# A change to a kernel

A Trainium2 kernel in raw Bass. Each change is traced through the code before it is run; then its result is given, and at the end why.

## The inputs

From the reference program:

~~~python
D_MODEL = 1024
BATCH = 1
SEQ = 256
DEPTH = 1
HEAD_DIM = 64
BLK = 128
NEG_INF = -1e30
SWA_WINDOW = 128
A_Q_HEADS = 4
A_KV_HEADS = 2
A_GROUP = A_Q_HEADS // A_KV_HEADS
A_COLS = (A_Q_HEADS + 2 * A_KV_HEADS) * HEAD_DIM
DILATED_PAIRS = ((128, 1), (512, 4), (2048, 16))
B_N_GROUPS = len(DILATED_PAIRS)
B_HEADS_PER_GROUP = 4
B_HEADS = B_N_GROUPS * B_HEADS_PER_GROUP
B_COLS = 3 * B_HEADS * HEAD_DIM
SEQ_ALIGN = BLK * max(d for _, d in DILATED_PAIRS)
C_HEADS = 8
C_NOPE = 64
C_ROPE = 32
C_V = 64
Q_LORA = 256
KV_LORA = 128
ROPE_THETA = 10000.0
C_COLS = Q_LORA + KV_LORA + C_ROPE
N_IN = A_COLS + B_COLS + C_COLS
D_MIX = A_Q_HEADS * HEAD_DIM + B_HEADS_PER_GROUP * HEAD_DIM + C_HEADS * C_V
N_BUCKETS = 32
MAX_DISTANCE = 2048
N_BIAS_HEADS = A_Q_HEADS + B_HEADS
N_GROUPS = 4
EXPERTS_PER_GROUP = 8
N_EXPERTS = N_GROUPS * EXPERTS_PER_GROUP
TOP_K = 2
D_EXPERT = 256
ROW_BLK = 256
DEEPNORM_ALPHA = (2 * DEPTH) ** 0.25
DEEPNORM_BETA = (8 * DEPTH) ** -0.25
def setup_inputs(seed=0):
    out = dict(first_inputs(seed))
    for name, value in second_inputs(seed + 1).items():
        if name != "x":
            out[name + "_2"] = value
    return out
def setup_inputs(seed=0):
    import zlib
    import numpy as np
    out = dict(_drawn_inputs(seed))
    spreads = {}
    factors = {'sinks': 7.357,
     'rel_bias': 2.99,
     'mla_q_norm': 4.641,
     'b_route_group': 4.45,
     'gqa_q_norm_2': 8.0,
     'gqa_k_norm_2': 8.0,
     'mem_norm_2': 8.0,
     'diff_lambda_2': 2.882,
     'diff_subln_2': 8.0,
     'b_route_expert': 2.982}
    for name, (base, spread) in spreads.items():
        noise = np.random.default_rng([zlib.crc32(name.encode()), seed]).standard_normal(out[name].shape)
        drawn = base * np.exp(spread * noise) if base else spread * noise
        out[name] = __import__('jax').numpy.asarray(drawn.astype(out[name].dtype))
    for name, factor in factors.items():
        out[name] = (out[name] * factor).astype(out[name].dtype)
    return out
~~~

## The kernel

This version passes the check below. Parts that the changes do not touch are left out, as marked.

~~~python
import math
from contextlib import ExitStack
import numpy as np
import concourse.bass as bass
from concourse import mybir
F32 = mybir.dt.float32
BF16 = mybir.dt.bfloat16
F32R = mybir.dt.float32r
I32 = mybir.dt.int32
ALU = mybir.AluOpType
ACT = mybir.ActivationFunctionType
X = mybir.AxisListType.X
P = 128
T = 256
D = 1024
KC = D // P
COLS = 256
SLOT = KC * COLS
RING = 12
NEG = -1.0e30
LOW = -3.0e38
HD = 64
A_HEADS, B_HEADS, B_GROUPS, C_HEADS = 4, 4, 3, 8
# ... lines 24 to 27 left out
A_COLS, B_COLS = 512, 2304
N_BUCKETS = 32
BIAS_HEADS = A_HEADS + B_HEADS * B_GROUPS
VALS = 3 * P - 1
GROUPS, PER_GROUP = 4, 8
EXPERTS = GROUPS * PER_GROUP
# ... lines 34 to 36 left out
AT_ONCE = 4
PLACES = P // AT_ONCE
BUNCHES = EXPERTS // AT_ONCE
ROUNDS = T // PLACES
ABSENT = -1024.0
LAYERS = 2
# ... lines 43 to 50 left out
CONST = {}
_at = 0
# ... lines 53 to 56 left out
def constants():
# ... lines 58 to 92 left out
    for g, dil in enumerate(DILATIONS):
        at = A_HEADS + g * B_HEADS
        seen[at:at + B_HEADS] = (dist >= 0) & (dist % dil == 0) & (dist // dil <= P)
    return {"const_table": np.ascontiguousarray(table, dtype=f), "const_bucket": of_bucket,
# ... lines 97 to 120 stand in the diff
    return 16 * sum(PIECES.get(ITEMS[m], 1) for m in range(n + 1) if slot_of(m) == slot_of(n))
TAKEN_BY_DVE = ("bias", "xt2", "y1", "logit", "logitT", "rank", "swap")
Y_ORDER = ((0, 0), (0, 1), (1, 0), (1, 1), (2, 0), (3, 0), (2, 1), (3, 1))
def schedule():
    turns = []
    jobs = [("xt", k) for k in range(4)] + [("bias",), ("cnat", 0), ("cnat", 1), ("vec",)]
# ... lines 127 to 129 left out
    jobs += [("tile1", 10)] + [("cqt", k) for k in range(4)] + [("tile1", 11)]
    turns.append((jobs, None))
    fill = [("bv", 0, 0), ("bv", 0, 1)]
    for g in range(1, B_GROUPS):
        fill += [("tile1", 4 + 2 * g), ("tile1", 5 + 2 * g), ("tile1", 10 + 2 * g), ("tile1", 11 + 2 * g),
# ... lines 135 to 153 stand in the diff
                jobs.append(("swap", l, n - 1))
        turns.append((jobs, None))
        steps = ([("D", l, h) for h in range(D_HEADS)] + [("G", l, h) for h in range(G_HEADS)]
                 + [("M", l, h) for h in range(M_HEADS)])
        tiles = [[6, 7], [8, 15], [16, 12], [13], [14], [17, 9], [18], [20], [19], [10], [22], [21], [23], [11], [], []]
        before, behind = ([[] for _ in range(len(steps) + 2)] for _ in range(2))
# ... lines 160 to 175 left out
JOBS = [job for jobs, _ in TURNS for job in jobs]
JOB = {job: n for n, job in enumerate(JOBS)}
BY_DVE = [job[0] in TAKEN_BY_DVE for job in JOBS]
def taken(n):
    return sum(BY_DVE[m] == BY_DVE[n] for m in range(n + 1))
STEPS = [s for _, s in TURNS if isinstance(s, tuple)]
STEP = {s: n for n, s in enumerate(STEPS)}
S_JOBS = {"A": 1, "B": 3, "C": 1, "D": 2, "G": 1, "M": 1}
T_JOBS = {"A": 1, "B": 3, "C": 1, "D": 1, "G": 1, "M": 1}
def s_first(step):
    return sum(S_JOBS[s[0]] for s in STEPS[:step])
# ... lines 187 to 192 left out
    for n, (kind, l, h) in enumerate(STEPS):
# ... lines 194 to 199 left out
OUT_OF = {n: g for g, steps in enumerate(OUTS) for n in steps}
LAST_OUT_1 = OUT_OF[STEP[("B", 0, B_HEADS - 1)]] + 1
# ... lines 202 to 206 left out
    kind = job[0]
# ... lines 208 to 216 left out
    if kind in ("mk", "mv"):
# ... lines 218 to 224 left out
for _n, _job in enumerate(JOBS):
    for _name in item_of(_job):
        LAST_JOB[_name] = _n
UNITS = 6
A_Q_TILES = (("tile1", 0), ("tile1", 1))
OF_TILES, OF_ITEMS = ("tile1", "tile2"), ("bv", "y1", "y2")
SPLITS = []
# ... lines 232 to 235 left out
SPLIT = {what: n for n, what in enumerate(SPLITS)}
UNIT_OWNER = [n for n, what in enumerate(SPLITS) for _ in range(1 if what[0] in OF_TILES else 2)]
def units_before(split):
    return UNIT_OWNER.index(split)
def users(split):
    what = SPLITS[split]
    return [JOB[what]] if what[0] in OF_TILES else [JOB[what + (tt,)] for tt in range(2)]
def freed_by(split):
    before = [UNIT_OWNER[u - UNITS] for u, owner in enumerate(UNIT_OWNER) if owner == split and u >= UNITS]
    return max((max(users(b)) for b in before), default=-1)
# ... lines 246 to 248 left out
OPENING = [SPLIT[("tile1", 0)]] + [SPLIT[("tile2", l, 0)] for l in range(LAYERS)]
AT_EXPERTS = range(OPENING[1], OPENING[1] + 3)
SPLIT_AT = {}
_at = 0
for _n in range(len(SPLITS)):
    _phase = max(p for p in range(len(OPENING)) if OPENING[p] <= _n)
    _ahead = _n - OPENING[_phase]
    if _ahead >= 3:
        _at = max(_at, users(_n - 3)[0])
# ... lines 258 to 265 stand in the diff
X_PARTS = [[(ALL, slice(4 * half, 4 * half + 4), ALL) for half in range(2)]] + [
    [(ALL, slice(4 * half, 4 * half + 4), slice(P * tt, P * tt + P)) for tt in range(2) for half in range(2)]] * LAYERS
def x_part(phase, part):
    return sum(len(parts) for parts in X_PARTS[:phase]) + part + 1
MIX_PARTS = [[(4, 8), (0, 3), (3, 4)]] + [[(0, 7), (7, 8)]] * LAYERS
# ... lines 271 to 274 left out
def build(nc, ins, out):
    ctx = ExitStack()
    with ctx:
        def sb(name, shape, dt=F32):
            return ctx.enter_context(nc.sbuf_tensor(name, shape, dt))
        def sem(name):
            return ctx.enter_context(nc.semaphore(name))
        with nc.sbuf_tensor("slots_before", [P, MIXERS_RING * SLOT], F32), \
                nc.sbuf_tensor("w_high", [P, UNITS * SLOT // 2], F32R) as w_high, \
# ... lines 284 to 288 left out
        ring = sb("ring", [P, RING * SLOT])
        xT = sb("xT", [P, KC * T])
        mixT = sb("mixT", [P, KC * T])
        const = sb("const", [P, N_CONST])
        x_nat = sb("x_nat", [P, 2 * D])
        tiles = sb("tiles", [P, TILES2 * T])
        v_nat = sb("v_nat", [P, 2048])
        q_c = sb("q_c", [P, C_HEADS * T])
        k_c = sb("k_c", [P, C_HEADS * T])
        v_c = sb("v_c", [P, 1024])
        bias = sb("bias", [P, BIAS_HEADS * T])
        probs = sb("probs", [P, 2 * 1152])
        probsT = sb("probsT", [P, 4 * 512])
        vecs = sb("vecs", [P, 41])
# ... lines 303 to 311 left out
        def bank(n):
            return psum[:, n, :]
# ... lines 314 to 316 left out
        ident, swap, headsum, before = c_("ident"), c_("swap"), c_("headsum"), c_("before")
# ... lines 318 to 329 left out
        def raw_of(n):
            what, s = SPLITS[n], slots[:, slot_of(item_split(n))]
# ... lines 332 to 348 left out
        vec_rows = q_c[:, 1024:1024 + P]
        c_nat = mixT[:, 0:2 * C_COLS].rearrange("p (t n) -> p t n", t=2)
        c_qT = mixT[:, 832:832 + 512].rearrange("p (k t) -> p k t", k=2)
        c_kvT = mixT[:, 1344:1600]
        rope_t = mixT[:, 1600:2048]
# ... lines 354 to 376 stand in the diff
        xn2 = probs[:, 0:2048].rearrange("p (t d) -> p t d", t=2)
        x4 = x_nat[:, :].rearrange("p (t k q) -> p t k q", t=2, k=KC)
# ... lines 379 to 390 left out
        mem_sq, mem_rs = col(2), col(2)
# ... lines 392 to 394 left out
        lam_p = v_nat[:, 1024:1280]
        sub_g = col(2)
        stats4 = ln_stats.rearrange("p (t c s) -> p t c s", t=2, c=2)
        mv3 = ln_mv.rearrange("p (t s) -> p t s", t=2)
# ... lines 399 to 405 stand in the diff
            return q_c[:, T * m:T * m + T]
        def exp_tile(n):
            m = GATE_TILES.index(n)
            return k_c[:, T * m:T * m + T]
# ... lines 410 to 420 left out
        chosen, gates, rank = rcol(64), rcol(64), rcol(64)
# ... lines 422 to 430 left out
        loaded = [sem(f"loaded{s}") for s in range(EXPERT_RING)]
        x_in, const_in, vec_in, small_in = sem("x_in"), sem("const_in"), sem("vec_in"), sem("small_in")
        const_rest_in = sem("const_rest_in")
        ln1_in, ln2_in, post_in = sem("ln1_in"), sem("ln2_in"), sem("post_in")
        table_in, bias_out, bias_in, mem_in = sem("table_in"), sem("bias_out"), sem("bias_in"), sem("mem_in")
        bias_b_in = sem("bias_b_in")
        p_ready = sem("p_ready")
        p_act, p_dve = sem("p_act"), sem("p_dve")
        setup = sem("setup")
        c_sums, c_rstd, c_scaled = sem("c_sums"), sem("c_rstd"), sem("c_scaled")
        qc_roped, kc_roped = sem("qc_roped"), sem("kc_roped")
        scores, maxed, exped = sem("scores"), sem("maxed"), sem("exped")
# ... lines 443 to 448 stand in the diff
        placed, gathered_ready, gathered_out = sem("placed"), sem("gathered_ready"), sem("gathered_out")
        back_ready, back_out = sem("back_ready"), sem("back_out")
        gu_half = sem("gu_half")
        gu_ready, gate_exped, hidden_done = sem("gu_ready"), sem("gate_exped"), sem("hidden_done")
        hT_ready, hT_out = sem("hT_ready"), sem("hT_out")
        y_ready, y0_out, y1_out, summed = sem("y_ready"), sem("y0_out"), sem("y1_out"), sem("summed")
        more_in, more_down_in, more_used = sem("more_in"), sem("more_down_in"), sem("more_used")
        moe_done = sem("moe_done")
        x_scaled = sem("x_scaled")
        y_sum, y_rstd, x_done = sem("y_sum"), sem("y_rstd"), sem("x_done")
        lam_sum, lam_exp = sem("lam_sum"), sem("lam_exp")
        sigmoid = sem("sigmoid")
        roped, squared, gate_silu, gated = sem("roped"), sem("squared"), sem("gate_silu"), sem("gated")
        o_squared, sub_done, k_copied = sem("o_squared"), sem("sub_done"), sem("k_copied")
        router_in, latent_in = sem("router_in"), sem("latent_in")
        highs, lows = sem("highs"), sem("lows")
        x_highs, x_lows, mix_highs, mix_lows = sem("x_highs"), sem("x_lows"), sem("mix_highs"), sem("mix_lows")
        act_chain, dve_chain, moe_chain = sem("act_chain"), sem("dve_chain"), sem("moe_chain")
        stored = sem("stored")
# ... lines 468 to 478 left out
        def _(sp):
            def source(name):
                w_in, w_out = ins["w_in"][0], ins["w_out"][0]
# ... lines 482 to 491 left out
                if name[:2] == "b_":
                    at = A_COLS + 768 * "qkv".index(name[2]) + 256 * int(name[3])
# ... lines 494 to 497 left out
                if name[:4] == "mem_":
                    at = 256 * "kv".index(name[4])
# ... lines 500 to 505 left out
            def load(n):
                name, s = ITEMS[n], slot_of(n)
                src = source(name)
                sp.dma_start(slots[:, s, :, 0:src.shape[2]], src).then_inc(loaded[s], 16)
            def used_up(n):
                if n in LAST_SPLIT:
# ... lines 512 to 546 stand in the diff
                e = b * AT_ONCE + j % AT_ONCE
                to = expert_slot(n)
                if j < GATE_UP:
                    half = j // AT_ONCE
                    for m, name in enumerate(("w_expert_gate", "w_expert_up")):
                        w = ins[name][0, e].rearrange("(p k) n -> p k n", p=P)
                        sp.dma_start(to[:, SLOT // 2 * m:SLOT // 2 * m + SLOT // 2].rearrange("p (k n) -> p k n", n=DE),
                                     w[:, 4 * half:4 * half + 4, :]).then_inc(loaded[slot_of(n)], 16)
                else:
                    sp.dma_start(to, ins["w_expert_down"][0, e].rearrange("(p k) n -> p (k n)", p=P)
                                 ).then_inc(loaded[slot_of(n)], 16)
            sp.dma_start(ident, ins["const_table"][:, 0:P]).then_inc(const_in, 16)
            sp.dma_start(x2, ins["x"][0].rearrange("(t p) d -> p t d", p=P)).then_inc(x_in, 16)
            for n in range(FIRST_EXPERT):
# ... lines 561 to 563 left out
                if n == 2:
                    sp.dma_start(const[:, P:N_CONST], ins["const_table"][:, P:N_CONST]).then_inc(const_rest_in, 16)
                    sp.wait_ge(p_dve, taken(JOB[("bias",)]))
                    sp.dma_start(bias_dram, bias_sb).then_inc(bias_out, 16)
                if n == 3:
# ... lines 569 to 575 stand in the diff
                load_expert(n)
            sp.wait_ge(routed, 1)
            some = sp.value_load(flags[0:1, 112:113], min_val=0, max_val=1)
            with sp.If(some):
                with sp.Fori(0, ROUNDS - 1) as r:
                    with sp.Fori(0, BUNCHES) as g:
                        flag = sp.value_load(flags[0:1, bass.ds(r * BUNCHES + g, 1)], min_val=0, max_val=1)
                        with sp.If(flag):
                            n = sp.value_load(flags[0:1, bass.ds(r * BUNCHES + g + 56, 1)], min_val=0, max_val=55)
                            sp.wait_ge(y_ready, n * 2 + 2 * BUNCHES)
# ... lines 586 to 608 left out
        def _(pool):
            def small_loads():
# ... lines 611 to 616 left out
                for at, name in ((35, "diff_subln_2"), (37, "gqa_q_norm_2"), (39, "gqa_k_norm_2")):
                    for j in range(2):
                        pool.dma_start(vec_rows[at:at + 2, HD * j:HD * j + HD], ins[name]).then_inc(vec_in, 16)
                pool.dma_start(sink, ins["sinks"][0].partition_broadcast(P)).then_inc(small_in, 16)
                pool.dma_start(route_b[0:GROUPS, :], ins["b_route_group"].rearrange("o g -> g o")).then_inc(small_in, 16)
                pool.dma_start(route_b[GROUPS:GROUPS + EXPERTS, :],
                               ins["b_route_expert"].rearrange("o g e -> (g e) o")).then_inc(small_in, 16)
# ... lines 624 to 626 left out
            pool.dma_start(router[:, :, 0:GROUPS],
                           ins["w_route_group"][0].rearrange("(k p) n -> p k n", p=P)).then_inc(router_in, 16)
            for g in range(GROUPS):
                pool.dma_start(router[:, :, GROUPS + PER_GROUP * g:GROUPS + PER_GROUP * (g + 1)],
                               ins["w_route_expert"][0, g].rearrange("(k p) n -> p k n", p=P)).then_inc(router_in, 16)
            pool.wait_ge(bias_out, 16)
# ... lines 633 to 644 stand in the diff
        @block.tensor
        def _(pe):
            def arrived(name):
                pe.wait_ge(loaded[slot_of(ITEM[name])], all_loaded(ITEM[name]))
# ... lines 649 to 675 left out
            def from_act(job):
                pe.wait_ge(p_act, taken(JOB[job]))
# ... lines 678 to 685 left out
            def turn4(dst, src4, k):
                for c in range(2):
                    for tt in range(2):
                        mm = pe.transpose(dst[:, c * T + tt * P:c * T + tt * P + P], src4[:, tt, 2 * k + c, :], ident)
                return mm
            def run(job, j):
# ... lines 692 to 761 left out
                            mm = pe.transpose(dst[0:C_QK, T * m + P * tt:T * m + P * tt + P],
                                              qc_nat[:, tt, C_QK * h:C_QK * h + C_QK], ident)
                elif kind == "bv":
# ... lines 765 to 776 stand in the diff
                                       start=(k == 0), stop=(k == KC - 1))
                elif kind == "mv":
                    l, tt = job[1:]
                    mm = natural(dst[:, 0:256], memT[l], tt, slot(f"mem_v{l}"), 0, 256)
# ... lines 781 to 908 left out
            def run_turn(step):
# ... lines 910 to 912 left out
                for m in range(T_JOBS[kind]):
# ... lines 914 to 917 left out
                    if kind in "AC":
                        at = [0, P, 2 * P]
                    elif kind == "B":
                        at = [P * m, 3 * P + T * m, 3 * P + T * m + P]
                    else:
                        at = [0, T, P, T + P]
# ... lines 924 to 996 left out
            def gate_up(b):
                for half in range(2):
                    pe.wait_ge(gathered_out, 2 * b + half + 1)
                    items = [bunch_item(b, AT_ONCE * half + e) for e in range(AT_ONCE)]
                    for n in items:
                        pe.wait_ge(loaded[slot_of(n)], all_loaded(n))
# ... lines 1003 to 1008 left out
                    if half == 0:
                        mm.then_inc(gu_half, 1)
                mm.then_inc(gu_ready, 1)
            def down(b):
                items = [bunch_item(b, GATE_UP + e) for e in range(AT_ONCE)]
                for n in items:
                    pe.wait_ge(loaded[slot_of(n)], all_loaded(n))
                for half in range(2):
                    for k in range(2):
                        for e, n in enumerate(items):
                            a = D * k + 512 * half
                            mm = pe.matmul(bank((7, 5)[half])[PLACES * e:PLACES * e + PLACES, :],
# ... lines 1021 to 1026 stand in the diff
                gather()
                pe.wait_ge(gathered_out, 2 * i + 2)
                for e in range(AT_ONCE):
# ... lines 1030 to 1037 left out
                mm.then_inc(gu_ready, 1)
# ... lines 1039 to 1042 left out
                for e in range(AT_ONCE):
                    pe.wait_ge(more_down_in, n * (16 * AT_ONCE) + 16 * (e + 1))
                    for half in range(2):
# ... lines 1046 to 1050 left out
                        if e == AT_ONCE - 1:
                            mm.then_inc(y_ready, 1)
                    if e < AT_ONCE - 1:
                        mm.then_inc(more_used, 1)
                pe.wait_ge(y0_out, i + 1)
# ... lines 1056 to 1062 stand in the diff
                gather()
                for b in range(BUNCHES):
                    gate_up(b)
                    if b == 0:
                        for m in range(4):
                            pe.matmul(bank(m), diagonal[:, P * (m // 2):P * (m // 2) + P],
# ... lines 1069 to 1074 stand in the diff
                        pe.wait_ge(routed, 1)
                        some = pe.value_load(flags[0:1, 112:113], min_val=0, max_val=1)
                    pe.wait_ge(hidden_done, b + 1)
                    turn_hidden(bank(6))
                    pe.wait_ge(hT_out, b + 1)
# ... lines 1080 to 1088 stand in the diff
                            flag = pe.value_load(flags[0:1, bass.ds(r * BUNCHES + g, 1)], min_val=0, max_val=1)
                            with pe.If(flag):
                                n = pe.value_load(flags[0:1, bass.ds(r * BUNCHES + g + 56, 1)], min_val=0, max_val=55)
# ... lines 1092 to 1121 left out
        def _(act):
            chain = [0]
            def link(ins_):
                chain[0] += 1
                ins_.then_inc(act_chain, 1)
                act.wait_ge(act_chain, chain[0])
# ... lines 1128 to 1131 left out
            def take(job, j):
# ... lines 1133 to 1149 left out
                elif kind == "ct":
                    for c in range(2):
                        op = act.activation(c_qT[:, c, :], src[:, T * c:T * c + T], ACT.Copy,
                                            scale=vecs[:, 32 + c:33 + c])
# ... lines 1154 to 1167 left out
                elif kind == "cqt":
                    k = job[1]
                    op = act.activation(qc3[0:C_QK, 2 * k:2 * k + 2, :],
                                        src[0:C_QK, :].rearrange("p (c t) -> p c t", c=2), ACT.Copy)
# ... lines 1172 to 1184 stand in the diff
                elif kind == "mv":
                    l, tt = job[1:]
                    op = act.activation(mem_v[:, l, tt, :], src[:, 0:256], ACT.Copy)
                elif kind == "tile2":
                    l, n = job[1:]
                    if 12 <= n <= 15:
                        act.activation(sq_tile(n), src[:, 0:T], ACT.Square).then_inc(squared, 1)
                        at = (37 if n < 15 else 39) + l
# ... lines 1193 to 1217 left out
            def exps(step):
# ... lines 1219 to 1248 left out
                else:
                    s = bank(b0 % 3)
                    for tt in range(2):
                        op = act.activation(pr[:, T * tt:T * tt + T], s[:, T * tt:T * tt + T], ACT.Exp,
                                            bias=n_[:, tt:tt + 1], scale=HD ** -0.5, accum_out=s_[:, tt:tt + 1])
# ... lines 1254 to 1277 left out
            def start_layer(l, tt):
                if l == 0:
                    act.wait_ge(ln_done, 2 + tt + 1)
                else:
                    act.wait_ge(x_done, 2 * (l - 1) + tt + 1)
                link(act.activation(xn2[:, tt, :], x2[:, tt, :], ACT.Square, accum_out=x_sq[:, tt:tt + 1]))
                link(inverse_root(x_rs[:, tt:tt + 1], x_sq[:, tt:tt + 1], 1.0 / D, eps6))
                act.activation(diagonal[:, P * tt:P * tt + P], ident, ACT.Copy, scale=x_rs[:, tt:tt + 1]
                               ).then_inc(x_scaled, 1)
            def high(n):
# ... lines 1288 to 1291 left out
                act.activation(split_like_raw(n)[0], raw_of(n), ACT.Copy).then_inc(highs, 1)
            def x_high(phase, part):
                if phase == 0:
                    act.wait_ge(p_act, taken(JOB[("xt", 3)]))
                else:
                    act.wait_ge(p_dve, taken(JOB[("xt2", phase - 1, part // 2, part % 2)]))
                own = X_PARTS[phase][part]
                act.activation(a_high3[own], (xT3 if phase else xT_1)[own], ACT.Copy).then_inc(x_highs, 1)
            def mix_high(phase, part):
                if part == 0:
                    act.wait_ge(p_ready, max(users(SPLIT[("y1", 0) if phase == 0 else ("y2", phase - 1, 0)] - 1)) + 1)
                    if phase:
                        act.wait_ge(gated, D_HEADS // 2 * phase)
                act.wait_ge(o_out, OUT_OF[STEP[MIX_LAST[phase][part]]] + 1)
                own = slice(*MIX_PARTS[phase][part])
                act.activation(a_high3[:, own, :], mix3[:, own, :], ACT.Copy).then_inc(mix_highs, 1)
            def memory():
                act.wait_ge(mem_sum, 1)
                link(inverse_root(mem_rs, mem_sq))
# ... lines 1311 to 1316 stand in the diff
                               ).then_inc(gathered_out, 1)
            def gate_exp(i):
                act.wait_ge(gu_ready, i + 1)
                act.activation(gate_e, bank(6)[:, 0:DE], ACT.Exp, scale=-1.0).then_inc(gate_exped, 1)
            def hidden_out(i, src):
                act.wait_ge(hT_ready, i + 1)
                act.activation(hiddenT, src[:, 0:256].rearrange("p (k s) -> p k s", k=2), ACT.Copy).then_inc(hT_out, 1)
            def y_half(i):
                act.wait_ge(y_ready, 2 * i + 1)
                act.activation(y_e[:, 0:512], bank(7), ACT.Copy).then_inc(y0_out, 1)
# ... lines 1327 to 1333 left out
            def experts():
                for half in range(2):
                    gathered_part(0, half, gathered2[0])
                for b in range(BUNCHES):
                    gate_exp(b)
                    if b + 1 < BUNCHES:
                        for half in range(2):
                            gathered_part(b + 1, half, gathered2[(b + 1) % 2])
                    hidden_out(b, bank(6))
# ... lines 1343 to 1348 stand in the diff
                    with act.Fori(0, ROUNDS - 1) as r:
                        with act.Fori(0, BUNCHES) as g:
                            flag = act.value_load(flags[0:1, bass.ds(r * BUNCHES + g, 1)], min_val=0, max_val=1)
# ... lines 1352 to 1357 stand in the diff
                    layer_stats(1, tt)
            j = step = drained = 0
            gates_due = []
            for jobs, what in TURNS:
                if what in STEP:
                    step = STEP[what]
# ... lines 1364 to 1381 stand in the diff
                    if job == ("tile1", 0):
                        act.wait_ge(c_sums, 1)
                        inverse_root(c_rs, c_sq).then_inc(c_rstd, 1)
                    if not BY_DVE[j]:
# ... lines 1386 to 1389 left out
                        if job[0] == "y2" and job[2] == 3:
                            l, tt = job[1], job[3]
                            act.wait_ge(y_sum, 2 * l + tt + 1)
                            inverse_root(y_rs[:, tt:tt + 1], y_ms[:, tt:tt + 1], 1.0 / D, eps6).then_inc(y_rstd, 1)
# ... lines 1394 to 1433 left out
        def _(dve):
            chain = [0]
            def link(ins_):
                chain[0] += 1
                ins_.then_inc(dve_chain, 1)
                dve.wait_ge(dve_chain, chain[0])
# ... lines 1440 to 1455 left out
            def rms(dst, src, n, junk, eps):
                link(dve.tensor_tensor_reduce(out=junk, in0=src, in1=src, scale=1.0, scalar=0.0,
                                              op0=ALU.mult, op1=ALU.add, accum_out=dst))
                return dve.tensor_scalar(dst, dst, 1.0 / n, eps, ALU.mult, ALU.add)
# ... lines 1460 to 1727 left out
            def places(g, r, then):
# ... lines 1729 to 1731 left out
                else:
                    rk, gt = (a[:, :, bass.ds(g * AT_ONCE, AT_ONCE)] for a in (rank3, gates3))
                    at = CONST["places"][0] + PLACES
# ... lines 1735 to 1756 left out
            def more_bunch(n, g, r):
                i = n + BUNCHES
                at = [0]
                def mlink(ins_):
                    at[0] += 1
                    ins_.then_inc(moe_chain, 1)
                    dve.wait_ge(moe_chain, n * LINKS + at[0])
# ... lines 1764 to 1768 left out
            def experts():
# ... lines 1770 to 1773 left out
                for b in range(BUNCHES):
                    hidden_of(b, link)
                    if b + 1 < BUNCHES:
                        back_copy(b + 1, backs[(b + 1) % 2])
# ... lines 1778 to 1783 stand in the diff
                        with dve.Fori(0, BUNCHES) as g:
                            flag = dve.value_load(flags[0:1, bass.ds(r * BUNCHES + g, 1)], min_val=0, max_val=1)
                            with dve.If(flag):
                                n = dve.value_load(flags[0:1, bass.ds(r * BUNCHES + g + 56, 1)], min_val=0, max_val=55)
# ... lines 1788 to 1848 left out
            for jobs, what in TURNS:
# ... lines 1850 to 1874 left out
                for job in jobs:
# ... lines 1876 to 1891 left out
                    if BY_DVE[j]:
                        take(job, j)
# ... lines 1894 to 1903 stand in the diff
                        dve.wait_ge(p_dve, taken(j))
                        moments(job[2], x_half)
                        centred(0, job[2], ln1_in, x_half)
# ... lines 1907 to 1964 left out
~~~

## The check

Each version is built for the chip and then run in the instruction-level simulator with its race detector on. The run must end, and the outputs must be finite and agree with the reference within bounds. A version can fail by a data race, a semaphore race, a deadlock, NaN or inf, wrong values, a read of memory that it has not written, or a refusal by the build. The simulator fills memory that was never written with NaN and refuses most reads of bytes that still belong to an earlier tile.

## Change 1, to the kernel above

~~~diff
--- before.py
+++ after.py
@@ -97,24 +97,34 @@
             "const_unseen": np.where(seen, 0.0, NEG).astype(f)}
 ITEMS = (["c_q", "c_kv", "a_q", "a_kv"]
          + [f"b_{x}{g}" for g in range(B_GROUPS) for x in "qkv"]
-         + ["mem_k0", "mem_k1"] + [f"w_out{s}" for s in range(4)] + ["mem_v1", "mem_v0"])
+         + [f"w_out{s}" for s in range(4)])
 FIRST_EXPERT = len(ITEMS)
 ITEMS += [f"bunch{b}_{k}" for b in range(BUNCHES) for k in range(3 * AT_ONCE)]
 LOAD_ORDER2 = [0, 1, 2, 3, 4, 7, 8, 6, 9, 10, 5, 11]
 for _l in range(LAYERS):
-    ITEMS += [f"in{_l}_{n}" for n in LOAD_ORDER2] + [f"out{_l}_{s}" for s in range(4)]
+    ITEMS += [f"mem_k{_l}", f"mem_v{_l}"] + [f"in{_l}_{n}" for n in LOAD_ORDER2] + [f"out{_l}_{s}" for s in range(4)]
 ITEM = {name: n for n, name in enumerate(ITEMS)}
-EXPERT_SLOTS = (12, 13, 1, 2, 3, 5, 6, 7, 8, 9, 10, 11, 14, 0, 15, 4, 16)
-EXPERT_RING = len(EXPERT_SLOTS)
+BIAS_LOW, BIAS_HIGH, PROBS_T, MIX_T, X_T, K_C, TILES_MID = range(RING, RING + 7)
+FIRST_SLOTS = (K_C, TILES_MID, BIAS_HIGH, BIAS_LOW, PROBS_T, 2, 3, 4, 0, 1, 6, 9, 7, 10, 5, 8, 11, MIX_T, X_T)
+ONCE = (TILES_MID, BIAS_HIGH, BIAS_LOW)
+EXPERT_RING = len(FIRST_SLOTS)
 PER_BUNCH = 12
+def expert_slots():
+    at = list(FIRST_SLOTS)
+    for i in range(PER_BUNCH * BUNCHES):
+        if at[i] not in ONCE:
+            at.append(at[i])
+    return at[:PER_BUNCH * BUNCHES]
+EXPERT_SLOTS = expert_slots()
 GATE_UP = 8
 FIRST2 = FIRST_EXPERT + PER_BUNCH * BUNCHES
 MIXERS_RING = 5
+MEM_AT = 3
 PIECES = {f"bunch{b}_{k}": 2 for b in range(BUNCHES) for k in range(GATE_UP)}
 def slot_of(n):
     if n < FIRST_EXPERT:
         return n % MIXERS_RING
-    return EXPERT_SLOTS[(n - FIRST_EXPERT) % EXPERT_RING] if n < FIRST2 else (n - FIRST2) % MIXERS_RING
+    return EXPERT_SLOTS[n - FIRST_EXPERT] if n < FIRST2 else (n - FIRST2) % MIXERS_RING
 def bunch_item(b, j):
     return FIRST_EXPERT + PER_BUNCH * b + j
 def all_loaded(n):
@@ -135,19 +145,17 @@
                  ("bv", g, 0), ("bv", g, 1)]
     steps = [("A", 0, h) for h in range(A_HEADS)] + [("C", 0, h) for h in range(C_HEADS)]
     for n, s in enumerate(steps):
-        turns.append((fill[n * len(fill) // 12:(n + 1) * len(fill) // 12], s))
-    turns[-1][0].extend([("mt", 0), ("mt", 1)])
-    of_b = [[("mt", 2), ("mt", 3)], [("mk", 0, 0)], [("mk", 0, 1), ("mk", 1, 0)], [("mk", 1, 1)]]
+        turns.append((fill[n:n + 1], s))
     for h in range(B_HEADS):
-        turns.append((of_b[h], ("B", 0, h)))
+        turns.append((fill[12 + h:13 + h], ("B", 0, h)))
     turns += [([], None), ([], None)]
     jobs = [("y1", s, tt) for s, tt in Y_ORDER]
-    jobs += [("mv", 0, 0), ("mv", 0, 1)]
-    jobs += [("x1t", k) for k in range(4)] + [("logit",), ("logitT",), ("mv", 1, 0), ("mv", 1, 1), ("rank",)]
+    jobs += [("x1t", k) for k in range(4)] + [("logit",), ("logitT",), ("rank",)]
     turns.append((jobs, None))
     turns.append(([], "experts"))
     for l in range(LAYERS):
-        jobs = [("xt2", l, tt, half) for tt in range(2) for half in range(2)]
+        jobs = [("mk", l, 0), ("mk", l, 1), ("xt2", l, 0, 0), ("xt2", l, 0, 1), ("mv", l, 0),
+                ("xt2", l, 1, 0), ("xt2", l, 1, 1), ("mv", l, 1)]
         for n in range(6):
             jobs.append(("tile2", l, n))
             if n >= 1:
@@ -258,8 +266,6 @@
     elif _phase == 0 or _ahead == 2:
         _at = max(_at, users(OPENING[_phase])[0] + _ahead - 2)
     _at = max(_at, freed_by(_n) + 1)
-    if SPLITS[_n] == ("y1", 2):
-        _at = max(_at, JOB[("mk", 0, 0)])
     if _n not in AT_EXPERTS:
         SPLIT_AT.setdefault(_at, []).append(_n)
 ALL = slice(None)
@@ -354,23 +360,24 @@
         qc_nat = probs[:, 0:1536].rearrange("p (t n) -> p t n", t=2)
         w_uq = bias[:, 1024:2560].rearrange("p (k n) -> p k n", k=2)
         w_ukv = bias[:, 2560:3584]
-        mem_nat = tiles[:, 4096:6144].rearrange("p (t d) -> p t d", t=2)
-        mem4 = tiles[:, 4096:6144].rearrange("p (t k q) -> p t k q", t=2, k=KC)
-        memT = [a[:, :].rearrange("p (k t) -> p k t", k=KC) for a in (xT, k_c)]
+        mem_nat = tiles[:, 2048:4096].rearrange("p (t d) -> p t d", t=2)
+        mem4 = tiles[:, 2048:4096].rearrange("p (t k q) -> p t k q", t=2, k=KC)
+        memT = [bias[:, 2048 * l:2048 * l + 2048].rearrange("p (k t) -> p k t", k=KC) for l in range(LAYERS)]
         mem_k = v_c[:, :].rearrange("p (l n t) -> p l n t", l=LAYERS, n=2)
         mem_v = v_nat[:, 1024:2048].rearrange("p (l t n) -> p l t n", l=LAYERS, t=2)
         places4 = tiles[:, 0:256].rearrange("p (t e s) -> p t e s", t=2, e=AT_ONCE)
         places2 = tiles[:, 0:256].rearrange("p (t s) -> p t s", t=2)
         weighed4 = tiles[:, 256:512].rearrange("p (t e s) -> p t e s", t=2, e=AT_ONCE)
         weighed2 = tiles[:, 256:512].rearrange("p (t s) -> p t s", t=2)
-        backs = [tiles[:, 512:768], tiles[:, 2560:2816]]
+        backs = [tiles[:, 512:768], tiles[:, 1536:1792]]
         gate_e = tiles[:, 768:1024]
         hidden = tiles[:, 1024:1280]
         hiddenT = tiles[:, 1280:1536].rearrange("p (k s) -> p k s", k=2)
-        y_e = tiles[:, 1536:2560]
+        y_e = v_nat[:, 0:1024]
         gathered2 = [q_c[:, 1024 * m:1024 * m + 1024].rearrange("p (k s) -> p k s", k=KC) for m in range(2)]
         more_g, more_u, more_d = (ring[:, SLOT * k:SLOT * k + SLOT] for k in (9, 10, 11))
-        beyond_ring = {12: bias[:, 2048:4096], 13: probsT[:, :], 14: mixT[:, :], 15: xT[:, :], 16: k_c[:, :]}
+        beyond_ring = {BIAS_LOW: bias[:, 0:2048], BIAS_HIGH: bias[:, 2048:4096], PROBS_T: probsT[:, :],
+                       MIX_T: mixT[:, :], X_T: xT[:, :], K_C: k_c[:, :], TILES_MID: tiles[:, 2048:4096]}
         def expert_slot(n):
             k = slot_of(n)
             return ring[:, SLOT * k:SLOT * k + SLOT] if k < RING else beyond_ring[k]
@@ -399,7 +406,7 @@
         bucket_sb, rel_sb = probsT[0:N_BUCKETS, 0:VALS + 1], probsT[0:N_BUCKETS, 384:384 + BIAS_HEADS]
         unseen_sb, bias_sb = probsT[0:BIAS_HEADS, 512:512 + VALS], probsT[0:BIAS_HEADS, 1024:1024 + VALS]
         rope_s = q_c[:, 0:512]
-        mem_junk = q_c[:, 0:D]
+        mem_junk = v_nat[:, 1024:2048]
         rope_a = q_c[:, 7 * T:8 * T]
         def sq_tile(n):
             m = n - 12 if n >= 12 else 4 + n
@@ -443,6 +450,7 @@
         normed, turned, turned_out = sem("normed"), sem("turned"), sem("turned_out")
         o_ready, o_out = sem("o_ready"), sem("o_out")
         mem_sum, mem_scaled = sem("mem_sum"), sem("mem_scaled")
+        mem_turned, memT_out = sem("mem_turned"), sem("memT_out")
         ln_var, ln_rstd, ln_done = sem("ln_var"), sem("ln_rstd"), sem("ln_done")
         route_dif, route_exp, route_m, route_x = sem("route_dif"), sem("route_exp"), sem("route_m"), sem("route_x")
         chosen_done, routed = sem("chosen_done"), sem("routed")
@@ -512,35 +520,35 @@
                     sp.wait_ge(lows, LAST_SPLIT[n] + 1)
                 else:
                     sp.wait_ge(p_ready, LAST_JOB[ITEMS[n]] + 1)
-            def free_for_experts(n):
-                i = n - FIRST_EXPERT
-                if i >= EXPERT_RING:
-                    b, j = divmod(i - EXPERT_RING, PER_BUNCH)
-                    if j < GATE_UP // 2:
-                        sp.wait_ge(gu_half, b + 1)
-                    elif j < GATE_UP:
-                        sp.wait_ge(gu_ready, b + 1)
-                    else:
-                        sp.wait_ge(y_ready, 2 * b + 2)
-                    return
-                k = slot_of(n)
-                if k < MIXERS_RING:
-                    used_up(max(m for m in range(FIRST_EXPERT) if slot_of(m) == k))
-                elif k == 12:
-                    sp.wait_ge(maxed, STEP[("B", 0, B_HEADS - 1)] + 1)
-                elif k == 13:
-                    sp.wait_ge(o_ready, LAST_OUT_1)
-                elif k == 15:
-                    sp.wait_ge(p_ready, JOB[("logit",)] + 1)
-                elif k == 16:
-                    sp.wait_ge(p_ready, JOB[("mv", 1, 1)] + 1)
-                else:
-                    sp.wait_ge(p_ready, JOB[("y1", 3, 1)] + 1)
-            def last_expert_use(k):
-                b, j = divmod(max(m for m in range(FIRST_EXPERT, FIRST2) if slot_of(m) == k) - FIRST_EXPERT, PER_BUNCH)
+            def expert_done(n):
+                b, j = divmod(n - FIRST_EXPERT, PER_BUNCH)
                 if j < GATE_UP // 2:
                     return gu_half, b + 1
                 return (gu_ready, b + 1) if j < GATE_UP else (y_ready, 2 * b + 2)
+            def last_expert_use(k):
+                return expert_done(max(m for m in range(FIRST_EXPERT, FIRST2) if slot_of(m) == k))
+            def free_for_experts(n):
+                k = slot_of(n)
+                earlier = [m for m in range(FIRST_EXPERT, n) if slot_of(m) == k]
+                if earlier:
+                    sp.wait_ge(*expert_done(earlier[-1]))
+                elif k < MIXERS_RING:
+                    used_up(max(m for m in range(FIRST_EXPERT) if slot_of(m) == k))
+                elif k < RING - 1:
+                    owners = {UNIT_OWNER[u] for u in range(units_before(OPENING[1])) if u % UNITS // 2 == (k - 5) % 3}
+                    sp.wait_ge(p_ready, max(max(users(n)) for n in owners) + 1)
+                elif k == K_C:
+                    sp.wait_ge(scores, s_first(STEP[("C", 0, C_HEADS - 1)]) + 1)
+                elif k == TILES_MID:
+                    sp.wait_ge(scores, s_first(STEP[("B", 0, B_HEADS - 1)]) + 3)
+                elif k in (BIAS_LOW, BIAS_HIGH):
+                    sp.wait_ge(maxed, STEP[("B", 0, B_HEADS - 1)] + 1)
+                elif k == PROBS_T:
+                    sp.wait_ge(o_ready, LAST_OUT_1)
+                elif k == X_T:
+                    sp.wait_ge(p_ready, JOB[("logit",)] + 1)
+                else:
+                    sp.wait_ge(p_ready, JOB[("y1", 3, 1)] + 1)
             def load_expert(n):
                 free_for_experts(n)
                 b, j = divmod(n - FIRST_EXPERT, PER_BUNCH)
@@ -569,7 +577,6 @@
                     sp.dma_start(w_uq, ins["w_uq"][0].rearrange("(k p) n -> p k n", p=P)).then_inc(latent_in, 16)
                     sp.dma_start(w_ukv, ins["w_ukv"][0]).then_inc(latent_in, 16)
                 if n == 4:
-                    sp.dma_start(mem_nat, ins["mem_2"][0].rearrange("(t p) d -> p t d", p=P)).then_inc(mem_in, 16)
                     sp.wait_ge(bias_out, 16)
                     sp.dma_start(bias3[:, 0:A_HEADS, :], shifted_rows(0, A_HEADS)).then_inc(bias_in, 16)
             for n in range(FIRST_EXPERT, FIRST2):
@@ -633,12 +640,14 @@
             pool.wait_ge(p_ready, JOB[("cv", 1)] + 1)
             pool.dma_start(bias3[:, A_HEADS:BIAS_HEADS, :], shifted_rows(A_HEADS, BIAS_HEADS - A_HEADS)
                            ).then_inc(bias_b_in, 16)
-            pool.wait_ge(p_ready, JOB[("mt", 3)] + 1)
             for n, name in enumerate(("ln1_g", "ln1_b")):
                 pool.dma_start(ln_row[:, n, :], ins[name][0].partition_broadcast(P)).then_inc(ln1_in, 16)
             pool.wait_ge(ln_done, 2)
             for n, name in enumerate(("ln2_g", "ln2_b")):
                 pool.dma_start(ln_row[:, n, :], ins[name][0].partition_broadcast(P)).then_inc(ln2_in, 16)
+            pool.wait_ge(gu_half, 1)
+            pool.dma_start(mem_nat, ins["mem_2"][0].rearrange("(t p) d -> p t d", p=P)).then_inc(mem_in, 16)
+            pool.wait_ge(p_ready, JOB[("mv", 0, 1)] + 1)
             for n in range(LAYERS):
                 pool.dma_start(post_row[:, n, :], ins["post_norm_2"][n].partition_broadcast(P)
                                ).then_inc(post_in, 16)
@@ -765,12 +774,9 @@
                     mm = natural_product(dst, job, x_low3, range(KC), {})
                 elif kind == "y1":
                     mm = output_product(dst, job, 0)
-                elif kind == "mt":
-                    pe.wait_ge(mem_scaled, 2)
-                    mm = turn4(dst, mem4, job[1])
                 elif kind == "mk":
                     l, n = job[1:]
-                    from_act(("mt", 3))
+                    pe.wait_ge(memT_out, KC // 2)
                     w = slot(f"mem_k{l}")
                     for k in range(KC):
                         mm = pe.matmul(dst[:, 0:T], w[:, k, P * n:P * n + P], memT[l][:, k, :],
@@ -1021,6 +1027,9 @@
                                            hiddenT[:, k, PLACES * e:PLACES * e + PLACES],
                                            expert_slot(n)[:, a:a + 512], start=(k == 0), stop=(k == 1))
                     mm.then_inc(y_ready, 1)
+            def turn_memory(k):
+                pe.wait_ge(mem_scaled, 2)
+                turn4(bank(4), mem4, k).then_inc(mem_turned, 1)
             def more_bunch(n):
                 i = n + BUNCHES
                 pe.wait_ge(placed, i + 1)
@@ -1056,7 +1065,6 @@
                 pe.wait_ge(y1_out, i + 1)
                 add_back(backs[0])
             def experts():
-                pe.wait_ge(p_act, taken(JOB[("mv", 1, 1)]))
                 pe.wait_ge(p_dve, taken(JOB[("rank",)]))
                 pe.wait_ge(setup, 2)
                 pe.wait_ge(placed, 1)
@@ -1069,6 +1077,8 @@
                                       x2[:, m // 2, 512 * (m % 2):512 * (m % 2) + 512],
                                       start=True, stop=False, skip_group_check=True)
                     if b + 1 < BUNCHES:
+                        if b > MEM_AT:
+                            pe.wait_ge(memT_out, b - MEM_AT)
                         pe.wait_ge(placed, b + 2)
                         gather()
                     else:
@@ -1080,9 +1090,12 @@
                     pe.wait_ge(back_out, min(b + 2, BUNCHES))
                     pe.wait_ge(gathered_out, 2 * min(b + 2, BUNCHES))
                     down(b)
+                    if MEM_AT <= b < MEM_AT + KC // 2:
+                        turn_memory(b - MEM_AT)
                     pe.wait_ge(y0_out, b + 1)
                     pe.wait_ge(y1_out, b + 1)
                     add_back(backs[b % 2])
+                pe.wait_ge(memT_out, KC // 2)
                 with pe.If(some):
                     with pe.Fori(0, ROUNDS - 1) as r:
                         with pe.Fori(0, BUNCHES) as g:
@@ -1172,13 +1185,6 @@
                 elif kind == "bv":
                     g, tt = job[1:]
                     op = act.activation(vb[:, tt, g, :], src[:, 0:256], ACT.Copy)
-                elif kind == "mt":
-                    k = job[1]
-                    for l in range(LAYERS):
-                        for c in range(2):
-                            at = 16 + 8 * l + 2 * k + c
-                            op = act.activation(memT[l][:, 2 * k + c, :], src[:, T * c:T * c + T], ACT.Copy,
-                                                scale=vecs[:, at:at + 1])
                 elif kind == "mk":
                     l, n = job[1:]
                     op = act.activation(mem_k[:, l, n, :], src[:, 0:T], ACT.Copy)
@@ -1311,6 +1317,14 @@
                 for tt in range(2):
                     act.activation(mem_nat[:, tt, :], mem_nat[:, tt, :], ACT.Copy, scale=mem_rs[:, tt:tt + 1]
                                    ).then_inc(mem_scaled, 1)
+            def memory_turned(k):
+                act.wait_ge(mem_turned, k + 1)
+                for l in range(LAYERS):
+                    for c in range(2):
+                        at = 16 + 8 * l + 2 * k + c
+                        op = act.activation(memT[l][:, 2 * k + c, :], bank(4)[:, T * c:T * c + T], ACT.Copy,
+                                            scale=vecs[:, at:at + 1])
+                op.then_inc(memT_out, 1)
             def gathered_part(i, half, to):
                 act.wait_ge(gathered_ready, 2 * i + half + 1)
                 act.activation(to[:, 4 * half:4 * half + 4, :], bank(4 + half).rearrange("p (k s) -> p k s", k=4), ACT.Copy
@@ -1343,6 +1357,10 @@
                     if b:
                         act.wait_ge(summed, b)
                     y_half(b)
+                    if b == MEM_AT - 1:
+                        memory()
+                    if MEM_AT <= b < MEM_AT + KC // 2:
+                        memory_turned(b - MEM_AT)
                 act.wait_ge(routed, 1)
                 some = act.value_load(flags[0:1, 112:113], min_val=0, max_val=1)
                 with act.If(some):
@@ -1352,6 +1370,7 @@
                             with act.If(flag):
                                 n = act.value_load(flags[0:1, bass.ds(r * BUNCHES + g + 56, 1)], min_val=0, max_val=55)
                                 more_bunch(n + BUNCHES)
+                act.wait_ge(y_ready, 2 * BUNCHES)
                 for n in AT_EXPERTS:
                     high(n)
                 for tt in range(2):
@@ -1364,18 +1383,17 @@
                     if due_out(step) is not None and STEPS[step - 2][0] == "D":
                         outs(due_out(step))
                     exps(step)
-                    if what == ("C", 0, 0):
-                        memory()
                     if what == ("B", 0, 2):
                         mix_high(0, 0)
                     drained = 0
                 for job in jobs:
                     for n in SPLIT_AT.get(j, ()):
                         high(n)
+                    if job == ("mk", 0, 1):
+                        start_layer(0, 0)
                     if job == ("xt2", 0, 0, 0):
-                        for tt in range(2):
-                            start_layer(0, tt)
-                    if job == ("xt2", 1, 0, 0):
+                        start_layer(0, 1)
+                    if job == ("mk", 1, 1):
                         start_layer(1, 1)
                     if job[0] == "xt2":
                         x_high(job[1] + 1, 2 * job[2] + job[3])
@@ -1778,6 +1796,10 @@
                     if b + 2 < BUNCHES:
                         places(b + 2, None, link)
                     y_half(b)
+                    if b == MEM_AT - 1:
+                        dve.wait_ge(mem_in, 16)
+                        link(rms(mem_sq[:, 0:1], mem_nat[:, 0, :], D, mem_junk, 1e-6))
+                        rms(mem_sq[:, 1:2], mem_nat[:, 1, :], D, mem_junk, 1e-6).then_inc(mem_sum, 1)
                 some = dve.value_load(flags[0:1, 112:113], min_val=0, max_val=1)
                 with dve.If(some):
                     with dve.Fori(0, ROUNDS - 1) as r:
@@ -1894,10 +1916,6 @@
                     if job[0] == "xt2" and job[3] == 1:
                         for part in (2 * job[2], 2 * job[2] + 1):
                             x_low_part(job[1] + 1, part)
-                    if job == ("cq", 0, 0):
-                        dve.wait_ge(mem_in, 16)
-                        link(rms(mem_sq[:, 0:1], mem_nat[:, 0, :], D, mem_junk, 1e-6))
-                        rms(mem_sq[:, 1:2], mem_nat[:, 1, :], D, mem_junk, 1e-6).then_inc(mem_sum, 1)
                     if job == ("cq", 1, 1):
                         latent_rope()
                     if job[:2] == ("y1", 3):
~~~

### Trace

1. The diff, in order.
 - ITEMS: mem_k/mem_v leave the first part (17 mixer items now) and open each layer's list.
 - FIRST_SLOTS (19 entries) and ONCE replace EXPERT_SLOTS; new slot ids run 12 to 18.
 - Turns: one `fill` job per step; "mt" jobs go; "mk"/"mv" move into the layer turns.
 - The `("y1", 2)` split constraint goes.
 - mem_nat moves to tiles 2048:4096, memT to bias, backs[1] to tiles 1536:1792, y_e to v_nat 0:1024, mem_junk to v_nat 1024:2048.
 - New semaphores mem_turned and memT_out; new sp free rules; pool loads mem_nat after `gu_half`.
 - PE, ACT and DVE do the memory norm, turn and copy inside the expert loop, through bank 4.
 - ACT gains `act.wait_ge(y_ready, 2 * BUNCHES)`; start_layer calls move.

2. Slot list. `expert_slots` starts with 19 ids and appends at[i] unless in ONCE. Item 19 repeats K_C (item 0); i=1, 2, 3 are skipped; item 20 repeats PROBS_T (item 4), 21 repeats slot 2 (item 5); item 24 repeats slot 0 (item 8). The period is 16. The list reaches 19+96-3=112 and is cut to 96. `loaded` has 19 semaphores, ids 0 to 18, so the index fits. `all_loaded` sums over slot_of, hence counts the new mapping.

3. Slot reuse. `expert_done(earlier[-1])` gives item 19: item 0 is b=0, j=0, so gu_half 1. Item 20 waits gu_ready 1 (j=4). Item 24 waits y_ready 2 (j=8). Could sp, loading in order, starve bunch 1? Its gate/up items are 12 to 19, and 19 needs only half 0 of bunch 0. No cycle.

4. First loads. K_C waits `scores` past C head 7, the last reader of k_c for scores. TILES_MID is tile1 8..15 and waits s_first(B3)+3, all three scores of the last B head. Both bias halves wait `maxed` for B3. Ring 5..10: w_high is UNITS*SLOT/2 = 3 SLOT, so `(k - 5) % 3` picks the unit pair in the high and low copies, and `u % UNITS // 2` matches; p_ready of every owner's last user covers the PE reads. Mixer slots 0..4 use used_up on the last of 17 items (slots 2,3,4,0,1 for items 12..16). X_T and MIX_T keep their previous logit and y1 waits.

5. fill. Two entries plus six for each of two groups makes 14. Twelve A/C steps take indices 0..11; B0 and B1 take `bv 2 0` and `bv 2 1`. Do these come after their use? ACT shows `due_out(step)` against `STEPS[step - 2]`, a lag for outs; the lines of PE's out issue are left out. Group 2's tile1 entries are indices 8..11, still ahead of B0. mix_high(0, 0), at B2, waits p_ready of the last split before y1, that is `bv 2`, issued at B0 and B1, which are earlier turns. No cycle shows.

6. mem_nat. Pool waits `gu_half` 1, raised by the last matmul of half 0 of bunch 0. TILES_MID holds item 1 (j=1), used in that half; the Trainium skill's TensorE page says matmuls complete in program order, so the read is over. TILES_MID is in ONCE, so no later weight lands there. y_e and backs[1] left 2048:2816, so nothing printed in the loop writes that range except mem_nat's own load and scaling. DVE waits mem_in 16, the full count.

7. ln_row loses its `mt 3` wait. That wait guarded old mem_nat at tiles 4096:6144. ln_row's location is left out. mem_nat no longer touches that range, and tile1's 16 tiles end at 4096. The post_row load gains a wait for mv(0, 1).

8. Memory chain. DVE at b=2 after y_half: rms twice, mem_sum 1. ACT at b=2: memory() waits mem_sum, scales mem_nat twice, mem_scaled 2. PE at b=3 after down(3): waits mem_scaled 2, four transposes into bank 4, mem_turned 1. ACT at b=3 after y_half(3): copies, memT_out 1. PE's y0_out 4 comes from y_half(3), before that copy. At b=6: mem_turned 4, memT_out 4. None waits on something issued behind it.

9. Bank 4. Gather of b+1 fills banks 4 and 5, and PE waits `gathered_out` 2*(b+2) before down(b), so ACT has read bank 4 before turn_memory. The next gather, at b=4, waits memT_out 1; b=5 waits 2; b=6 waits 3; b=7 does not gather. The wait for 4 after the loop covers the extra rounds. down uses banks 7 and 5; add_back's sums are in 0..3. The bank used for the back turn is left out, but back_out is awaited before down.

10. memT in bias. Items 2 and 3 (j=2, 3) sit there, both half 0 of bunch 0, and ONCE keeps them from returning. ACT writes at b=3, behind gu_ready waits. Scale columns 16..31 of vecs hold the norms as before. fp32 transposes and ACT copies out of PSUM are legal.

11. y_e and mem_junk in v_nat: readers of vb are first-layer PE outs, ended before the experts through y1. mem_junk is DVE scratch; mem_v is written by ACT later, behind mem_sum. lam_p shares 1024:1280; the old mem_v writes there came earlier than mem_junk does now, so that order is no tighter.

12. Removed PE wait p_act for mv(1, 1): are any job banks still being read when experts start? `p_dve` rank remains; rank follows logit, which needs xT from the ACT copies of x1t. That closes it through data.

13. Layer turn: mk(0, 0) is now first, and it waits memT_out rather than anything from x2. Could it overwrite banks 0..3 before DVE reads the expert sums? The job-to-bank lines are left out. Banks 0..2 are scores (`bank(b0 % 3)`); if jobs sit in the upper banks, the closing waits on hT_out, y0_out and y1_out cover the expert readers. This stays open but unproved.

14. ACT order. start_layer(0, 0) after mk(0, 0) waits ln_done 3, whose ACT inputs (layer_stats) are already issued. start_layer(1, 1) at mk(1, 1) waits x_done 2, fed by the earlier y_rstd. The AT_EXPERTS highs overwrite ring units that hold expert weights; `y_ready` 2*BUNCHES closes the last down. mem_k0 goes to slot 0 after last_expert_use; in0 items follow in slots 2 and up.

15. Weighing. No certain fault was met. The riskiest printed access is bank 4's memory turn, closed by `pe.wait_ge(memT_out, b - MEM_AT)` and the gathered_out wait. The remaining risks are mk(0, 0)'s bank and unseen aliases of bias, which would show as a race. The forecast is a pass.

Verdict before the run: it passes the check (chance of passing: 70 in 100).

### Result

The version passed the check. It also gave the right result on a Trainium2 chip.

## Why change 1 passed

A near version failed with a data race:

~~~text
RaceCondition: Single-core race (core 0)
WRITE(w_high) without proper synchronization with prior op READ(ring) which is PE instruction #1616, but this WRITE is only synchronized with PE instructions through #1613.
Prior Instruction I-2662 :  PE Matmult out=[dt.float32@psum_set+264704:[[4096, 32], [1, 512]]] in=[dt.float32@ring_set+10752:[[24576, 128], [1, 512]], dt.float32@tiles_set+1344:[[6144, 128], [1, 32]]] start_tensor_calc=True stop_tensor_calc=False tile_size=(128, 32) tile_position=(0, 64) 
[cut]
~~~

From that version to this one:

~~~diff
--- before.py
+++ after.py
@@ -1371,4 +1371,5 @@
                                 n = act.value_load(flags[0:1, bass.ds(r * BUNCHES + g + 56, 1)], min_val=0, max_val=55)
                                 more_bunch(n + BUNCHES)
+                act.wait_ge(y_ready, 2 * BUNCHES)
                 for n in AT_EXPERTS:
                     high(n)
~~~

The tightest place is the end of the ACT expert loop. `high(n)` for `AT_EXPERTS` writes `w_high`, which is declared right after `slots_before` (five slots) and spans three slots, so it covers ring slots 5 to 7. Those bytes hold expert weights.

`FIRST_SLOTS` repeats with a period of 16, so item 94 (bunch 7, `GATE_UP + 2`) lands in slot 5. Bunch 7's `down` raises `y_ready` to 15 after half 0 and 16 after half 1. ACT's own `y_half` waits only for `2 * i + 1`, which is 15, so without another wait ACT can start `high` while half 1 still reads slot 5.

The near version's message shows exactly this read. `ring_set+10752` is 5 × 2048 + 512: slot 5, half 1, k = 0. `tile_position=(0, 64)` means e = 2. The write was ordered only after PE #1613, which fits the last matmul of half 0, with #1616 third in half 1.

`act.wait_ge(y_ready, 2 * BUNCHES)` waits for 16 and closes it. The rule comes from the message: a write must be ordered after the last read of the same bytes. In the old 17-slot order, slot 5's last item was 90 (j = 6, half of one expert's gate and up weights), finished by `gu_ready`, so that slot was safe there.

The trace in hindsight. Step 14 decided it: it names the `high` writes over expert weights and the `y_ready` wait that closes them. Step 15 ranks bank 4 as the riskiest access instead, while the near version failed at step 14's place. 

Step 13 left the bank of mk(0, 0) open; steps 5, 7, 9, 11 and 13 lean on left-out lines (the out order, ln_row's place, the back turn's bank, the value readers, the job banks). The pass shows no race there in the simulated run; the extra rounds beyond the main loop are not shown to have run.

To carry over. When a change reorders which ring slot holds which weight, find the last reader of every slot that another buffer overlays, and check that the overwriting engine waits for that reader's final increment rather than for the half it consumes itself.
